# A change to a kernel

A Trainium2 kernel in raw Bass. Each change is traced through the code before it is run; then its result is given, and at the end why.

## The inputs

From the reference program:

~~~python
D_MODEL = 1024
BATCH = 1
SEQ = 512
DEPTH = 1
EPS = 1e-6
ROPE_THETA = 500000.0
ROT_FRAC = 4
GLA_HEADS = 4
GLA_DK = 64
GLA_DV = 128
GLA_GATE_RANK = 16
GLA_TAU = 16.0
GLA_CHUNK = 64
DSA_HEADS = 8
DSA_HD = 64
IDX_HEADS = 8
IDX_DIM = 64
DSA_TOPK_MAX = 256
Q_BLOCK = 128
N_GROUPS = 4
EXPERTS_PER_GROUP = 8
N_EXPERTS = N_GROUPS * EXPERTS_PER_GROUP
EXPERT_TOPK = 2
D_EXPERT = D_MODEL // 4
N_BRANCHES = 2
N_MOD = 6
GLA_QK = GLA_HEADS * GLA_DK
GLA_V = GLA_HEADS * GLA_DV
DSA_W = DSA_HEADS * DSA_HD
IDX_Q = IDX_HEADS * IDX_DIM
SPLIT_SIZES = (GLA_QK, GLA_QK, GLA_V, GLA_V, GLA_GATE_RANK,
               DSA_W, DSA_W, DSA_W, IDX_Q, IDX_DIM, IDX_HEADS,
               N_BRANCHES * D_MODEL)
D_IN = sum(SPLIT_SIZES)
kernel_name = "hybrid_gla_dsa_hmoe_block"
_drawn_inputs = setup_inputs
def setup_inputs(seed: int = 0) -> dict:
    key = jax.random.key(seed)
    ks = jax.random.split(key, 32)
    D = D_MODEL
    def nrm(k, shape, scale):
        return jax.random.normal(k, shape, jnp.float32) * scale
    def gain(k, n):
        return 1.0 + 0.02 * jax.random.normal(k, (DEPTH, n), jnp.float32)
    return {
        "x": nrm(ks[0], (BATCH, SEQ, D), 1.0),
        "c": nrm(ks[1], (BATCH, D), 1.0),
        "positions": jnp.broadcast_to(jnp.arange(SEQ, dtype=jnp.int32), (BATCH, SEQ)),
        "w_ada": nrm(ks[2], (DEPTH, D, N_MOD * D), 0.2 * D ** -0.5),
        "b_ada": nrm(ks[3], (DEPTH, N_MOD * D), 0.02),
        "g_pre_mix": gain(ks[4], D),
        "g_post_mix": gain(ks[5], D),
        "g_pre_ffn": gain(ks[6], D),
        "g_post_ffn": gain(ks[7], D),
        "w_in": nrm(ks[8], (DEPTH, D, D_IN), D ** -0.5),
        "w_gla_a2": nrm(ks[9], (DEPTH, GLA_GATE_RANK, GLA_QK), GLA_GATE_RANK ** -0.5),
        "b_gla_a": nrm(ks[10], (DEPTH, GLA_QK), 0.1),
        "g_gla_out": gain(ks[11], GLA_DV),
        "g_idx_k": gain(ks[12], IDX_DIM),
        "w_proj_gla": nrm(ks[13], (DEPTH, GLA_V, D), GLA_V ** -0.5),
        "w_proj_dsa": nrm(ks[14], (DEPTH, DSA_W, D), DSA_W ** -0.5),
        "w_out": nrm(ks[15], (DEPTH, D, D), D ** -0.5),
        "w_router_g": nrm(ks[16], (DEPTH, D, N_GROUPS), D ** -0.5),
        "b_router_g": nrm(ks[17], (DEPTH, N_GROUPS), 0.01),
        "w_router_e": nrm(ks[18], (DEPTH, D, N_EXPERTS), D ** -0.5),
        "b_router_e": nrm(ks[19], (DEPTH, N_EXPERTS), 0.01),
        "w_e_gate": nrm(ks[20], (DEPTH, N_EXPERTS, D, D_EXPERT), D ** -0.5),
        "w_e_up": nrm(ks[21], (DEPTH, N_EXPERTS, D, D_EXPERT), D ** -0.5),
        "w_e_down": nrm(ks[22], (DEPTH, N_EXPERTS, D_EXPERT, D), D_EXPERT ** -0.5),
    }
def setup_inputs(seed=0):
    import zlib
    import numpy as np
    out = dict(_drawn_inputs(seed))
    spreads = {}
    factors = {'g_pre_mix': 4.93,
     'g_post_mix': 8.0,
     'g_pre_ffn': 2.994,
     'g_post_ffn': 8.0,
     'b_gla_a': 5.221,
     'g_gla_out': 7.908,
     'g_idx_k': 6.909,
     'b_router_g': 5.991,
     'b_router_e': 5.545}
    for name, (base, spread) in spreads.items():
        noise = np.random.default_rng([zlib.crc32(name.encode()), seed]).standard_normal(out[name].shape)
        drawn = base * np.exp(spread * noise) if base else spread * noise
        out[name] = __import__('jax').numpy.asarray(drawn.astype(out[name].dtype))
    for name, factor in factors.items():
        out[name] = (out[name] * factor).astype(out[name].dtype)
    return out
~~~

## The kernel

This version passes the check below. Parts that the changes do not touch are left out, as marked.

~~~python
from contextlib import ExitStack
import numpy as np
import concourse.bass as bass
from concourse import mybir
ALU = mybir.AluOpType
ACT = mybir.ActivationFunctionType
F32 = mybir.dt.float32
F32R = mybir.dt.float32r
BF16 = mybir.dt.bfloat16
I32 = mybir.dt.int32
U32 = mybir.dt.uint32
AX = mybir.AxisListType
P = 128
D = 1024
SEQ = 512
TT = SEQ // P
KD = D // P
EPS = 1e-6
GLA_H, GLA_DK, GLA_DV, RANK = 4, 64, 128, 16
# ... lines 20 to 28 left out
PAIRS = HEADS // 2
SIZES = (256, 256, 512, 512, RANK, 512, 512, 512, 512, 64, 8, 2 * D)
OFF = [0] + [int(v) for v in np.cumsum(SIZES)]
(O_GQ, O_GK, O_GV, O_GG, O_GA, O_DQ, O_DK, O_DV, O_IQ, O_IK, O_IW, O_BG) = OFF[:12]
NS = RANK + 64 + 8
# ... lines 34 to 44 left out
NU = TT * PAIRS
# ... lines 46 to 52 left out
        self.full, self.free, self.at = full, free, {}
# ... lines 54 to 57 left out
def layer(nc, x, c, positions, w_ada, b_ada, g_pre_mix, g_post_mix, g_pre_ffn, g_post_ffn, w_in,
# ... lines 59 to 66 left out
    ada_v = w_ada[0].rearrange("(k p) n -> p k n", p=P)
# ... lines 68 to 73 left out
    with ExitStack() as ctx:
# ... lines 75 to 78 left out
        def rounded(name, n):
            return nc.alloc_sbuf_tensor_at(name + "_r", [P, n], F32R, offset=place[name])
# ... lines 81 to 99 stand in the diff
        xg = kv[:, 0:2048].rearrange("p (b n) -> p b n", b=2)
        h2g = kv[:, 2048:4096].rearrange("p (b k n) -> p b k n", b=2, k=KD)
        gqk = sb("gqk", [P, 4, SEQ])
        relu = gqk[:, 0:2, :]
        gvs = sb("gvs", [P, 4096])
        gv = gvs[:, 0:2048].rearrange("p (t n) -> p t n", t=TT)
        gs = gvs[:, 2048:4096].rearrange("p (t n) -> p t n", t=TT)
        mk_mem = sb("mk_mem", [P, TT * SEQ])
        mask = mk_mem[:, 0:(TT - 1) * SEQ].rearrange("p (t n) -> p t n", n=SEQ)
        kiT = mk_mem[:, (TT - 1) * SEQ:]
        sig_mem = sb("sig_mem", [P, 4096])
# ... lines 111 to 114 left out
        h2T = sig_mem[:, 2048:4096].rearrange("p (b k n) -> p b k n", b=2, k=KD)
        yb = sig_mem[:, 0:2048].rearrange("p (b n) -> p b n", b=2)
        ffn_in = gvs[:, 1312:1352].rearrange("p (a k) -> p a k", k=KD)
        gact = sig_mem[:, 2048:2560].rearrange("p (b n) -> p b n", b=2)
        aact = sig_mem[:, 2560:3072].rearrange("p (b n) -> p b n", b=2)
        actT = sig_mem[:, 3072:3584].rearrange("p (b k n) -> p b k n", b=2, k=2)
# ... lines 121 to 126 stand in the diff
        kN = gla_mem[:, 1536:1792]
        state = gla_mem[:, 1792:2048].rearrange("p (r n) -> p r n", r=2)
        oan = gla_mem[:, 2048:2560]
        gmb = gla_mem[:, 1024:2048]
        gfb = gla_mem[:, 2048:3072]
        w_small = gvs[:, 0:KD * NS].rearrange("p (k n) -> p k n", k=KD)
        ikw = gvs[:, KD * NS:(KD + TT) * NS].rearrange("p (t n) -> p t n", t=TT)
# ... lines 134 to 149 left out
        c32 = sb("c32", [P, KD, 32])
# ... lines 151 to 191 left out
        arena_r, gvs_r, gqk_r, qT_r, kv_r, qs_r, mk_r, sig_r, gla_r = (rounded(name, n) for name, n in (
            ("arena", 4 * WELEM), ("gvs", 4096), ("gqk", 2048), ("qT", 2048), ("kv", 4096), ("qs_mem", 4096), ("mk_mem", TT * SEQ), ("sig_mem", 4096), ("gla_mem", 3072)))
        qi_r, stage_r = qs_r[:, 0:2048], qs_r[:, 2048:4096]
# ... lines 195 to 210 stand in the diff
            if b:
                return qi_r[:, 1024 * part + n:1024 * part + n + size]
# ... lines 213 to 220 stand in the diff
        in_pair = lg[:, 0:2 * NPAIR].rearrange("p (w n) -> p w n", w=2)
        hi_ge = sig_mem[:, 896:896 + 2 * TT * (NOVP + 1)].rearrange("p (c n) -> p c n", c=2 * TT)
        hi_d = sig_mem[:, 3712:3712 + 2 * TT * NOVP].rearrange("p (c n) -> p c n", c=2 * TT)
# ... lines 224 to 247 left out
        ring_out = sem("ring_out")
# ... lines 249 to 251 left out
        hraw, h_ready = sem("hraw"), sem("h_ready")
# ... lines 253 to 255 left out
        ikw_in, ki_ready, wi_ready = sem("ikw_in"), sem("ki_ready"), sem("wi_ready")
        qiT_ready, kiT_ready, qT_ready, kT_ready, val_ready = (sem(n) for n in ("qiT_ready", "kiT_ready", "qT_ready", "kT_ready", "val_ready"))
        gaT_ready, z_in, zexp_ready, b_ready = (sem(n) for n in ("gaT_ready", "z_in", "zexp_ready", "b_ready"))
# ... lines 259 to 271 left out
        rss_ready, rms_ready, rsq_ready, x1_ready, xss_ready, xms_ready, xsq_ready, xn2_ready = (
            sem(n) for n in ("rss_ready", "rms_ready", "rsq_ready", "x1_ready", "xss_ready", "xms_ready", "xsq_ready", "xn2_ready"))
# ... lines 274 to 277 left out
        ada_in = [sem("ada_in0"), sem("ada_in1")]
# ... lines 279 to 290 left out
        hi_ready, lo_ready = sem("hi_ready"), sem("lo_ready")
# ... lines 292 to 294 left out
        items = [("ada", 0, q) for q in range(4)]
        items += [("in", O_IQ), ("in", O_DK), ("in", O_DQ), ("in", O_DV), ("in", O_GQ), ("in", O_GV), ("in", O_GG)]
        items += [("in", O_BG), ("in", O_BG + D), ("proj", 0), ("in", O_BG + 512), ("in", O_BG + D + 512), ("proj", 1)]
        items += [("out", 0), ("out", 1)]
        item_at = {it: n for n, it in enumerate(items)}
# ... lines 300 to 306 stand in the diff
            eng.wait_ge(ring_in[n % 4], 16 * (n // 4 + 1 + extra))
        def filled(eng, turn, name=None):
            name = name or where[turn]
            eng.wait_ge(bank[name].full, bank[name].at[turn] + 1)
            return ps[name], bank[name].free
        @block.tensor
        def _(pe):
# ... lines 314 to 331 left out
            nc.tensor.matmul(g[:, 0:228], ones[0:1, :], rows[:, :], start=True, stop=True).then_inc(bank["G"].full, 1)
# ... lines 333 to 339 left out
            def ada(grp):
# ... lines 341 to 343 left out
                for k in range(KD):
                    it = ("ada", grp, k // 2)
                    if k % 2 == 0:
                        ring_wait(pe, it)
# ... lines 348 to 351 left out
                    if k % 2 == 1:
                        last.then_inc(ring_out, 1)
                pe.wait_ge(ring_out, item_at[("ada", grp, 3)] + 1)
                pe.sem_inc(full, 1)
            def ada_step(m):
                grp, k = 1 + m // KD, m % KD
                pe.wait_ge(ada_in[m % 2], 16 * (m // 2 + 1))
                if k == 0:
                    take("O", ("ada", grp))
# ... lines 361 to 367 stand in the diff
                    pe.wait_ge(ada_out, m + 1)
                    pe.sem_inc(bank["O"].full, 1)
# ... lines 370 to 377 left out
            def inproj(it, tt):
                if it in splits:
                    return inproj_split(it, tt)
                ring_wait(pe, it)
# ... lines 382 to 387 stand in the diff
                    pe.wait_ge(full, bank[where[(it, tt)]].at[(it, tt)] + 1)
                    pe.sem_inc(ring_out, 1)
            def split_matmul(acc, lhs, rhs, start, stop):
# ... lines 391 to 420 stand in the diff
                    pe.sem_inc(ring_out, 1)
            nstage = [0]
            def turn_stage(what, tt):
                pe.wait_ge(stage_roped, nstage[0] + 1)
                t, full = take_next("T", (what, tt))
                for cb in range(4):
# ... lines 427 to 443 stand in the diff
                ada_step(TT + tt)
# ... lines 445 to 464 left out
            for n in range(3 * PAIRS):
                index_scores(1 + n // PAIRS, n % PAIRS)
                if n in (1, 3):
# ... lines 468 to 471 left out
                    nc.tensor.matmul(z[:, :], a2[:, r * P:(r + 1) * P], gaT[:, :], start=True, stop=True).then_inc(bank["G"].full, 1)
# ... lines 473 to 488 left out
            def attn_out(u):
# ... lines 490 to 505 left out
                last.then_inc(bank["O"].full, 1)
            def gla_scores(ch):
# ... lines 508 to 513 left out
                for r in range(2):
                    for i in range(NB):
                        for hh in range(2):
                            lo = 64 * hh
# ... lines 518 to 521 left out
            def gla_out(ch):
# ... lines 523 to 527 left out
                for r in range(2):
                    for hh in range(2):
                        h, lo = 2 * r + hh, 64 * hh
# ... lines 531 to 574 left out
            def branches(n, tt):
                split_wait(("proj", n))
                w = parts(("proj", n), KD)
                for b, key in enumerate(("g", "q")):
                    split_wait(key)
                    src = parts(key, 4)
# ... lines 581 to 584 left out
                if tt == TT - 1:
                    pe.wait_ge(full, bank[where[("y", n, tt, 1)]].at[("y", n, tt, 1)] + 1)
                    pe.sem_inc(ring_out, 1)
# ... lines 588 to 605 left out
            def x1_turn(tt):
                for half in range(2):
                    pe.wait_ge(x1_ready, 2 * tt + half + 1)
# ... lines 609 to 613 left out
            def router_bias():
# ... lines 615 to 619 left out
                last.then_inc(bank["G"].full, 1)
            def router(tt):
# ... lines 622 to 626 left out
                last.then_inc(bank["G"].full, 1)
            def out_proj(tt):
                for n in range(2):
                    split_wait(("out", n))
# ... lines 631 to 642 left out
                if tt == TT - 1:
                    pe.wait_ge(full, bank[where[("out", tt, 1)]].at[("out", tt, 1)] + 1)
                    pe.sem_inc(ring_out, 2)
            def ranks(tt):
# ... lines 647 to 651 left out
                last.then_inc(bank["O"].full, 1)
# ... lines 653 to 714 left out
            def turn_act(j, b):
                pe.wait_ge(act_ready, j + 1)
                pe.wait_ge(bank["O"].free, base["O"] + j)
                for q in range(2):
                    last = nc.tensor.transpose(ps["O"][:, q * P:(q + 1) * P], aact[:, b, q * P:(q + 1) * P], ident[:, :])
                last.then_inc(bank["O"].full, 1)
# ... lines 721 to 755 left out
        def _(sp):
            for tt in range(TT):
                sp.dma_start(x_in[:, tt, :], x_v[:, tt, :]).then_inc(ld_x[tt], 16)
            vecs = (g_pre_mix, g_pre_ffn, g_post_mix, g_post_ffn)
            for n, v in enumerate(vecs):
                sp.dma_start(vrows[8 * n:8 * n + 8, :], v[0].rearrange("(k p) -> k p", p=P)).then_inc(ld_vec, 16)
            sp.dma_start(vrows[32:34, :], b_gla_a[0].rearrange("(k p) -> k p", p=P)).then_inc(ld_vec, 16)
            sp.dma_start(vrows[34:42, :], c[0].rearrange("(k p) -> k p", p=P)).then_inc(ld_vec, 16)
            sp.dma_start(vrows[42:90, :], b_ada[0].rearrange("(k p) -> k p", p=P)).then_inc(ld_vec, 16)
# ... lines 765 to 771 stand in the diff
                    sp.dma_start(dst.rearrange("p (k n) -> p k n", k=2), ada_v[:, 2 * q:2 * q + 2, grp * 2048:(grp + 1) * 2048]).then_inc(s, 16)
                elif it[0] == "in":
                    sp.dma_start(dst.rearrange("p (k n) -> p k n", k=KD), win_v[:, :, it[1]:it[1] + 512]).then_inc(s, 16)
                elif it[0] == "proj":
                    w = dst.rearrange("p (b k n) -> p b k n", b=2, k=4)
                    for b, src in enumerate((pg_v, pd_v)):
                        sp.dma_start(w[:, b, :, :], src[:, :, it[1] * 512:(it[1] + 1) * 512]).then_inc(s, 16)
                else:
# ... lines 780 to 789 stand in the diff
                if n == 8:
                    sp.dma_start(w_rt[:, :, 0:GROUPS], w_router_g[0].rearrange("(k p) n -> p k n", p=P)).then_inc(ld_rt, 16)
                    sp.dma_start(w_rt[:, :, GROUPS:], w_router_e[0].rearrange("(k p) n -> p k n", p=P)).then_inc(ld_rt, 16)
            def gate_up(z, q, e):
                for n, src in enumerate((weg_v, weu_v)):
                    dst = gu_sets[z][q][:, 2048 * n:2048 * (n + 1)]
                    sp.dma_start(dst, src[bass.ds(e, 1), :, :].rearrange("a p n -> p (a n)")).then_inc(we_in[z], 16)
            def down(z, q, e):
                sp.dma_start(down_sets[z][q], wed_v[bass.ds(e, 1), :, :].rearrange("a p n -> p (a n)")).then_inc(wd_in[z], 16)
            def experts(z, e0, e1_, g=None, g_turn=None, turn=None):
                if g is not None:
                    sp.wait_ge(bank[g].full, moe_base[g] + g_turn)
                gate_up(z, 0, e0)
                gate_up(z, 1, e1_)
                if turn is not None:
# ... lines 805 to 818 stand in the diff
                experts(j % 3, 2 * j, 2 * j + 1, MOE_G[(j - 3) % 2], (j - 3) // 2 + 1, j - 2)
            sp.wait_ge(route_ready, 1)
            n_ov = sp.value_load(ovi[0:1, NOV:NOV + 1], min_val=0, max_val=NOV // 2)
            with sp.If(n_ov > 0):
                with sp.Fori(0, n_ov) as v:
# ... lines 824 to 826 left out
            sp.wait_ge(y_stored[1], 16 * NPAIR // 2)
            sp.wait_ge(y_stored[0], 16 * (NPAIR // 2 + n_ov))
            for tt in range(TT):
                sp.dma_start(yc[:, tt, :, :], y_dram.rearrange("(w t p) n -> t p w n", w=2, p=P)[tt]).then_inc(yc_in[tt], 16)
            for tt in range(TT):
                sp.wait_ge(fin_ready, tt + 1)
                sp.dma_start(out_v[:, tt, :], x1(tt)).then_inc(out_done, 16)
            sp.wait_ge(out_done, 16 * TT)
        @block.gpsimd
        def _(pool):
            def step(ins):
                pstep_n[0] += 1
                ins.then_inc(pstep, 1)
                pool.wait_ge(pstep, pstep_n[0])
# ... lines 841 to 887 left out
            for n, src in enumerate((g_pre_ffn[0], b_ada[0, 3 * D:4 * D], b_ada[0, 4 * D:5 * D], mod_dram[0], mod_dram[1])):
                pool.dma_start(ffn_in[:, n, :], src.rearrange("(p k) -> p k", p=P)).then_inc(ld_ffn, 16)
            def gla_exponents(ch):
# ... lines 891 to 893 left out
                for r in range(2):
# ... lines 895 to 897 left out
                    pool.tensor_tensor(expo[:, r, 0:512].rearrange("p (i s) -> p i s", i=NB), ref.broadcast_to([P, NB, P]),
                                       b.unsqueeze(1).broadcast_to([P, NB, P]), ALU.subtract).then_inc(ex_sub, 1)
                    pool.tensor_tensor(expo[:, r, 512:640].rearrange("p (i t) -> p i t", i=NB), b3, ref.broadcast_to([P, NB, BLK]),
                                       ALU.subtract).then_inc(ex_sub, 1)
            pool.wait_ge(b_ready, 2 * TT)
# ... lines 903 to 961 left out
        def _(act):
            scratch = kv[:, 0:D]
            for tt in range(TT):
                act.wait_ge(ld_x[tt], 16)
                nc.scalar.activation(scratch[:, 0:D], x_in[:, tt, :], ACT.Square, accum_out=st[:, tt:tt + 1]).then_inc(ss_ready, 1)
# ... lines 967 to 974 left out
            for k in range(0, KD, 2):
                t, free = filled(act, ("x", k))
                nc.scalar.copy(hT[:, k, :], t[:, :]).then_inc(free, 1)
                act.wait_ge(free, bank[where[("x", k)]].at[("x", k)] + 1)
                act.sem_inc(hraw, 1)
            def mod_row(grp):
# ... lines 981 to 985 left out
                nc.scalar.copy(mrow[:, :], a[:, :]).then_inc(mrow_ready, 1)
                act.wait_ge(mrow_ready, grp + 1)
                act.sem_inc(free, 1)
# ... lines 989 to 1009 stand in the diff
            def to_stage(turn):
# ... lines 1011 to 1014 left out
                nc.scalar.copy(stage[:, n % 4, :], a[:, :]).then_inc(stage_in, 1)
# ... lines 1016 to 1019 left out
            def spread(turn, dst, done):
                t, free = filled(act, turn)
                nc.scalar.copy(dst, t[:, :].rearrange("p (c n) -> p c n", c=4)).then_inc(done, 1)
# ... lines 1023 to 1027 left out
                act.wait_ge(ada_out, m - 1)
                ada_load(m)
# ... lines 1030 to 1037 stand in the diff
                ada_next(TT + tt + 2)
            t, free = filled(act, "ki")
            nc.scalar.copy(kiT, t[:, :]).then_inc(kiT_ready, 1)
# ... lines 1041 to 1043 left out
            nc.scalar.copy(gaT[:, :], t[0:RANK, :]).then_inc(gaT_ready, 1)
# ... lines 1045 to 1049 left out
            def do_dv(tt):
                spread(("dq", tt), qT[:, :, tt * P:(tt + 1) * P], qT_ready)
                a, free = filled(act, (("in", O_DV), tt))
                nc.scalar.copy(val[:, tt, :], a[:, :]).then_inc(val_ready, 1)
# ... lines 1054 to 1056 left out
            for n in range(3 * PAIRS):
# ... lines 1058 to 1072 left out
                    nc.scalar.activation(zz[:, 2, :, :], zz[:, 1, :, :], ACT.Ln, bias=1.0).then_inc(zexp_ready, 1)
                if n + 2 < KD:
# ... lines 1075 to 1080 stand in the diff
                act.wait_ge(done, count)
                act.sem_inc(free, 1)
            fill = [lambda cb=cb: simple((("in", O_GQ), cb), gqk[:, cb, :], gqk_ready, cb + 1, scale=GLA_DK ** -0.5 if cb < 2 else 1.0) for cb in range(4)]
            fill += [lambda tt=tt: simple((("in", O_GV), tt), gv[:, tt, :], gv_ready, tt + 1) for tt in range(TT)]
            fill += [lambda tt=tt: simple((("in", O_GG), tt), gs[:, tt, :], gs_in, tt + 1, func=ACT.Silu) for tt in range(TT)]
# ... lines 1086 to 1091 left out
            def gla_exp(ch):
                act.wait_ge(ex_in, ch + 1)
                nc.scalar.activation(expo[:, :, 0:640], expo[:, :, 0:640], ACT.Exp, scale=1.0 / TAU).then_inc(ex_exp, 1)
                b = bT[:, :, ch * P:(ch + 1) * P]
# ... lines 1096 to 1102 stand in the diff
                    r = h // 2
                    nc.scalar.activation(gscr, o[:, r * P:(r + 1) * P], ACT.Square, accum_out=st[:, 16 + h:17 + h]).then_inc(oss_ready, 1)
# ... lines 1105 to 1107 left out
            for u in range(NU + 1):
# ... lines 1109 to 1123 left out
                if u:
                    v = u - 1
# ... lines 1126 to 1131 stand in the diff
                    act.wait_ge(pT_ready[0], v + 1)
                    act.sem_inc(free, 1)
                    o, free = filled(act, ("att", v), "O")
                    nc.scalar.copy(qT[:, vp, vq * P:(vq + 1) * P], o[:, 0:P]).then_inc(ob_ready, 1)
                    act.wait_ge(ob_ready, v + 1)
                    act.sem_inc(free, 1)
                if not odd and 0 <= ch < TT:
                    t, free = filled(act, ("kN", ch))
                    if ch:
                        filled(act, ("state", ch - 1))
# ... lines 1142 to 1151 stand in the diff
            act.wait_ge(oa_ready, TT)
            filled(act, ("gm", 0), "G")
            filled(act, ("gm", 1), "O")
            split_hi("g")
# ... lines 1156 to 1173 stand in the diff
            def out_squares(tt, n):
                a, _ = filled(act, ("out", tt, n))
# ... lines 1176 to 1180 left out
            def squares(tt):
                act.wait_ge(x1_ready, 2 * tt + 2)
                if tt + 2 < TT:
                    act.dma_start(xres[:, tt % 2, :], x_v[:, tt + 2, :]).then_inc(ld_xr[tt % 2], 16)
                nc.scalar.activation(scratch[:, 0:D], x1(tt), ACT.Square, accum_out=st[:, 33:34]).then_inc(xss_ready, 1)
                act.wait_ge(xss_ready, tt + 1)
            def turned(tt):
# ... lines 1188 to 1190 left out
                nc.scalar.copy(h2T[:, tt % 2, 4:8, :], t[:, :].rearrange("p (k n) -> p k n", k=4)).then_inc(h2T_ready[1], 1)
# ... lines 1192 to 1199 left out
            def shifted(dst, src, k, done):
                return nc.scalar.activation(dst, src, ACT.Identity, bias=shift2[:, k:k + 1], scale=scale2[:, k:k + 1]).then_inc(done, 1)
            act.wait_ge(h2m_ready, 1)
            def mix_copy(tt):
                if tt == 1:
                    act.wait_ge(ring_out, item_at[("proj", 1)] + 1)
                if tt >= 2:
                    filled(act, ("out", tt - 2, 1))
                for half in range(2):
                    t, _ = filled(act, ("mix", tt, half))
                    nc.scalar.copy(mixT(tt % 2, 0, 512 * half, 512), t[:, :]).then_inc(mixT_ready[0], 1)
            mix_copy(0)
            mix_copy(1)
            act.wait_ge(ring_out, item_at[("proj", 1)] + 1)
# ... lines 1214 to 1231 left out
            for n in range(2):
                g, free = filled(act, ("gf", n), f"A{n}")
                nc.scalar.copy(gfb[:, n * 512:(n + 1) * 512], g[:, :]).then_inc(free, 1)
# ... lines 1235 to 1243 left out
            def act_taken(j, b):
                act.wait_ge(bank["O"].full, moe_base["O"] + j + 1)
                nc.scalar.copy(actT[:, b, :, :], ps["O"][:, 0:DE].rearrange("p (k n) -> p k n", k=2)).then_inc(actT_ready, 1)
                act.wait_ge(actT_ready, j + 1)
                act.sem_inc(bank["O"].free, 1)
            def y_right(j, b, stores):
# ... lines 1250 to 1252 left out
                nc.scalar.copy(yb[:, b, 512:1024], ps["A1"][:, :]).then_inc(yb_act, 1)
# ... lines 1254 to 1292 left out
        def _(dve):
            dn = [0]
            def step(ins):
                dn[0] += 1
                ins.then_inc(dstep, 1)
                dve.wait_ge(dstep, dn[0])
# ... lines 1299 to 1315 left out
            for bits in (2 ** 8, 2 ** 18, None):
                part = round(rest * bits) / bits if bits else rest
# ... lines 1318 to 1321 left out
            rsqrt_in(st[:, 4:8], st[:, 0:4], D).then_inc(rs_ready, 1)
# ... lines 1323 to 1327 left out
            V.tensor_tensor(c32[:, :, :], vT[:, 34:42].unsqueeze(2).broadcast_to([P, KD, 32]), cs[:, :].unsqueeze(2).broadcast_to([P, KD, 32]), ALU.mult).then_inc(c32_ready, 1)
# ... lines 1329 to 1347 left out
            step(V.scalar_tensor_tensor(scale1[:, :], modT[:, 0, 8:16], 1.0, vT[:, 0:8], ALU.add, ALU.mult))
            for k in range(KD):
# ... lines 1350 to 1367 stand in the diff
            step(V.tensor_reduce(st[:, 44:48], ik, AX.X, ALU.add))
            step(V.tensor_scalar(st[:, 44:48], st[:, 44:48], 1.0 / 64, None, ALU.mult))
            mu = st[:, 44:48].unsqueeze(2).broadcast_to([P, TT, 64])
            step(V.tensor_tensor(ik, ik, mu, ALU.subtract))
            step(V.tensor_tensor(kin[:, :, 0, :], ik, ik, ALU.mult))
            step(V.tensor_reduce(st[:, 48:52], kin[:, :, 0, :], AX.X, ALU.add))
            V.tensor_scalar(wi[:, :, :], ikw[:, :, RANK + 64:NS], 8 ** -0.5, None, ALU.mult).then_inc(wi_ready, 1)
# ... lines 1375 to 1381 left out
            step(V.tensor_tensor(kin[:, :, 1, HALF:ROT], ki[:, :, 0:HALF], rope[:, 3, :, :], ALU.mult))
            step(V.tensor_tensor(ki[:, :, 0:HALF], ki[:, :, 0:HALF], rope[:, 2, :, :], ALU.mult))
# ... lines 1384 to 1389 stand in the diff
                step(V.max(m8[:, :], work))
                step(V.match_replace(work, m8[:, :], work, TAKEN))
# ... lines 1392 to 1400 left out
            for n in range(3 * PAIRS):
# ... lines 1402 to 1404 left out
                for hh in range(2):
                    h = 2 * hp + hh
                    dve.wait_ge(relu_ready, 2 * n + hh + 1)
                    if h == 0:
                        ins = V.tensor_scalar(acc, relu[:, hh, 0:w], wi[:, tq, 0:1], None, ALU.mult)
                    else:
                        ins = V.scalar_tensor_tensor(acc, relu[:, hh, 0:w], wi[:, tq, h:h + 1], acc, ALU.mult, ALU.add)
                    ins.then_inc(relu_used, 1)
# ... lines 1413 to 1427 left out
                if n == 8:
                    dve.wait_ge(zexp_ready, 2)
                    for r in range(2):
                        step(V.scalar_tensor_tensor(zz[:, 3, r, :], zz[:, 0, r, :], 0.0, zz[:, 2, r, :], ALU.min, ALU.subtract))
                        for ch in range(TT):
                            cut = slice(ch * P, (ch + 1) * P)
# ... lines 1434 to 1439 stand in the diff
            step(V.scalar_tensor_tensor(scale2[:, :], scale2[:, :], 1.0, ffn_in[:, 0, :], ALU.add, ALU.mult))
# ... lines 1441 to 1495 left out
            for u in range(NU + 1):
                tq, hp = u // PAIRS, u % PAIRS
# ... lines 1498 to 1503 stand in the diff
                        if u >= 2:
                            filled(dve, ("p", u - 2, hh))
                        hidden = causal0[:, :] if tq == 0 else mask[:, tq - 1, 0:w]
                        step(V.tensor_tensor_reduce(out=prob[:, u % 2, hh, 0:w], in0=s[:, 0:w], in1=hidden, scale=1.0, scalar=-3e38,
# ... lines 1508 to 1513 left out
                    for hh in range(2):
                        dve.wait_ge(p_exp, 2 * u + hh + 1)
                        step(V.reciprocal(sm[:, hh, z + 3:z + 4], sm[:, hh, z + 2:z + 3]))
                        V.tensor_scalar(prob[:, u % 2, hh, 0:w], prob[:, u % 2, hh, 0:w], sm[:, hh, z + 3:z + 4], None, ALU.mult).then_inc(p_ready, 1)
# ... lines 1518 to 1524 left out
                if u:
# ... lines 1526 to 1528 left out
                    if v >= 2:
                        filled(dve, ("att", v - 2), "O")
                    V.tensor_copy(probT[:, v % 2, 1, 0:m], t[:, 0:m]).then_inc(pT_ready[1], 1)
                    dve.wait_ge(pT_ready[1], v + 1)
# ... lines 1533 to 1543 stand in the diff
            def gate_take(tag, dst):
                for n, name in enumerate(("G", "O")):
# ... lines 1546 to 1554 stand in the diff
                    dve.wait_ge(sig_ready, n * 2 * TT + ab * TT + tt + 1)
                    a, free = filled(dve, ("y", n, tt, ab))
                    step(V.tensor_tensor(sig[:, ab, tt, :], a[:, :], sig[:, ab, tt, :], ALU.mult))
# ... lines 1558 to 1573 left out
            def shifted(dst, src, k, done):
                return V.tensor_scalar(dst, src, scale2[:, k:k + 1], shift2[:, k:k + 1], ALU.mult, ALU.add).then_inc(done, 1)
            def out_scaled(tt, n):
                a, free = filled(dve, ("out", tt, n))
                dve.wait_ge(rss_ready, 2 * tt + n + 1)
                if n:
                    step(V.tensor_tensor(st[:, 28:29], st[:, 28:29], st[:, 29:30], ALU.add))
                    rsqrt_in(st[:, 30:31], st[:, 28:29], D).then_inc(rms_ready, 1)
                step(V.tensor_tensor(x1(tt)[:, n * 512:(n + 1) * 512], a[:, :], gmb[:, n * 512:(n + 1) * 512], ALU.mult))
                dve.sem_inc(free, 1)
            def residual(tt):
# ... lines 1585 to 1587 left out
                for n in range(2):
                    part = slice(n * 512, (n + 1) * 512)
                    V.scalar_tensor_tensor(x1(tt)[:, part], x1(tt)[:, part], st[:, 32:33], xres[:, tt % 2, part], ALU.mult, ALU.add).then_inc(x1_ready, 1)
# ... lines 1591 to 1595 left out
            def norm_x1(tt):
                dve.wait_ge(xss_ready, tt + 1)
                rsqrt_in(st[:, 34:35], st[:, 33:34], D).then_inc(xms_ready, 1)
# ... lines 1599 to 1604 left out
            def mix_copy(tt):
                if tt >= 2:
                    filled(dve, ("out", tt - 2, 1))
                for half in range(2):
                    t, free = filled(dve, ("mix", tt, half))
                    dve.wait_ge(mixT_ready[0], 2 * tt + half + 1)
                    V.tensor_tensor(mixT(tt % 2, 1, 512 * half, 512), t[:, :], mixT(tt % 2, 0, 512 * half, 512), ALU.subtract).then_inc(mixT_ready[1], 1)
# ... lines 1612 to 1765 left out
            for tt in range(TT):
# ... lines 1767 to 1770 left out
                rsqrt_in(st[:, 41:42], st[:, 40:41], D).then_inc(fsq_in, 1)
# ... lines 1772 to 1798 left out
~~~

## The check

Each version is built for the chip and then run in the instruction-level simulator with its race detector on. The run must end, and the outputs must be finite and agree with the reference within bounds. A version can fail by a data race, a semaphore race, a deadlock, NaN or inf, wrong values, a read of memory that it has not written, or a refusal by the build. The simulator fills memory that was never written with NaN and refuses most reads of bytes that still belong to an earlier tile.

## Change 1, to the kernel above

~~~diff
--- before.py
+++ after.py
@@ -81,19 +81,14 @@
         def sem(name):
             return ctx.enter_context(nc.semaphore(name))
         arena = sb("arena", [P, 4 * WELEM])
-        ring = arena[:, 0:4 * 4096].rearrange("p (s n) -> p s n", s=4)
-        hT = arena[:, 16384:20480].rearrange("p (k n) -> p k n", k=KD)
-        prob = arena[:, 20480:22528].rearrange("p (b h n) -> p b h n", b=2, h=2)
-        probT = arena[:, 22528:24576].rearrange("p (b h n) -> p b h n", b=2, h=2)
-        adab = arena[:, 20480:24576].rearrange("p (b n) -> p b n", b=2)
         yc = arena[:, 0:8192].rearrange("p (t w n) -> p t w n", t=TT, w=2)
-        wexp = arena[:, :].rearrange("p (s n) -> p s n", s=4)
         qs_mem = sb("qs_mem", [P, 4096])
         qi_mem, stage_mem = qs_mem[:, 0:2048], qs_mem[:, 2048:4096]
         qiT = qi_mem.rearrange("p (c n) -> p c n", c=4)
         expo = qi_mem[:, 0:1792].rearrange("p (r n) -> p r n", r=2)
         qT = sb("qT", [P, PAIRS, SEQ])
         kv = sb("kv", [P, 4096])
+        hT = kv[:, :].rearrange("p (k n) -> p k n", k=KD)
         kT = kv[:, 0:2048].rearrange("p (c n) -> p c n", c=PAIRS)
         val = kv[:, 2048:4096].rearrange("p (t n) -> p t n", t=TT)
         mix = kv[:, :].rearrange("p (t n) -> p t n", t=TT)
@@ -121,6 +116,8 @@
         stage = stage_mem.rearrange("p (s n) -> p s n", s=4)
         xres = stage_mem.rearrange("p (b n) -> p b n", b=2)
         diag = stage_mem[:, 0:D]
+        prob = stage_mem.rearrange("p (b h n) -> p b h n", b=2, h=2)
+        probT = sig_mem[:, 2048:4096].rearrange("p (b h n) -> p b h n", b=2, h=2)
         gla_mem = sb("gla_mem", [P, 3072])
         bT = gla_mem[:, 0:1024].rearrange("p (r n) -> p r n", r=2)
         scT = gla_mem[:, 1024:1536].rearrange("p (h n) -> p h n", h=4)
@@ -195,16 +192,22 @@
         spots = {0: 0, 1: 4096, 2: 8192, 3: 12288, "H": 16384, "B": 20480}
         area = {key: arena[:, n:n + 4096] for key, n in spots.items()}
         area_r = {key: arena_r[:, n:n + 4096] for key, n in spots.items()}
-        area_r["G"] = gvs_r[:, :]
         g_all, q_all = (v[:, :, :].rearrange("p a n -> p (a n)") for v in (gqk, qT))
-        splits = {key: (area[raw], area_r[lo], area_r[hi]) for key, raw, lo, hi in (
-            (("in", O_DK), 1, 1, 3), ("h", "H", "G", "B"), (("proj", 0), 1, 1, 3), (("in", O_BG + 512), 2, 2, "H"), (("in", O_BG + D + 512), 0, 0, 3),
-            (("proj", 1), 1, 1, 2), (("out", 0), "H", "H", "B"), (("out", 1), 3, 3, "G"))}
+        adab = [q_all, gvs[:, 2048:4096]]
+        ada_spot = (0, 1, "H", "B")
+        split_order = [("in", O_DK), ("in", O_DQ), ("in", O_DV), ("in", O_GQ), ("in", O_GV), ("in", O_GG), ("in", O_BG), ("in", O_BG + D),
+                       ("proj", 0), ("in", O_BG + 512), ("in", O_BG + D + 512), ("proj", 1), ("out", 0), ("out", 1)]
+        home = {key: ((0, 1), (3, 2))[n % 2] for n, key in enumerate(split_order)}
+        home[("out", 0)], home[("out", 1)] = ("H", "B"), (0, 1)
+        splits = {key: (area[lo], area_r[lo], area_r[hi]) for key, (lo, hi) in home.items()}
+        splits["h"] = (kv[:, :], area_r["H"], area_r["B"])
         splits["g"], splits["q"] = (g_all, gqk_r[:, :], qi_r), (q_all, qT_r[:, :], stage_r)
-        h_first = ([gqk_r[:, P * TT * k:P * TT * (k + 1)] for k in range(4)] + [qT_r[:, P * TT * k:P * TT * (k + 1)] for k in range(4)],
-                   kv_r[:, :].rearrange("p (k n) -> p k n", k=KD))
-        split_at = {key: n for n, key in enumerate(["h_first", ("in", O_DK), "h", ("proj", 0), "g", "q", ("in", O_BG + 512), ("in", O_BG + D + 512),
-                                                    ("proj", 1), ("out", 0), ("out", 1)])}
+        split_at = {key: 4 * n for n, key in enumerate(["h"] + split_order[:9] + ["g", "q"] + split_order[9:])}
+        in_units = [("in", O_GV), ("in", O_GG), ("in", O_BG), ("in", O_BG + D)]
+        hi_units, lo_units = ((0,), (1, 2), (3,), ()), ((), (0,), (1, 2), (3,))
+        dv, gq = ("in", O_DV), ("in", O_GQ)
+        hi_index = {4: [(dv, 0)], 5: [(dv, 1), (dv, 2)], 6: [(dv, 3)], 9: [(gq, 0), (gq, 1)], 10: [(gq, 2), (gq, 3)]}
+        lo_index = {5: [(dv, 0)], 6: [(dv, 1), (dv, 2)], 7: [(dv, 3)], 10: [(gq, 0)], 11: [(gq, 1), (gq, 2), (gq, 3)]}
         def parts(key, k):
             return [v.rearrange("p (k n) -> p k n", k=k) for v in (splits[key][2], splits[key][1])]
         def mixT(b, part, n, size):
@@ -213,8 +216,8 @@
             return mk_r[:, 1024 * part + n:1024 * part + n + size]
         def x1(tt):
             return (g_all if tt < 2 else q_all)[:, D * (tt % 2):D * (tt % 2 + 1)]
-        gu_sets = [[wexp[:, 2 * z + q, 0:4096] for q in range(2)] for z in range(2)] + [[gvs[:, :], qs_mem[:, :]]]
-        down_sets = [[wexp[:, 2 * z + q, 4096:6144] for q in range(2)] for z in range(2)] + [[mk_mem[:, :], gla_mem[:, 0:2048]]]
+        gu_sets = [[gvs[:, :], area[3]], [area[0], area[1]], [area["H"], area["B"]]]
+        down_sets = [[area[2][:, 0:2048], area[2][:, 2048:4096]], [mk_mem[:, :], qs_mem[:, 0:2048]], [qs_mem[:, 2048:4096], gla_mem[:, 0:2048]]]
         lo_hot = kv_r[:, 3072:4096].rearrange("p (t w n) -> p t w n", t=TT, w=2)
         hi_hot = gla_r[:, 2048:2304].rearrange("p (t w a n) -> p t w a n", t=TT, w=2, a=2)
         rtmp2 = rtmp_mem[:, 64:128].rearrange("p (w e) -> p w e", w=2)
@@ -300,7 +303,7 @@
         def slot_of(it):
             if it in splits:
                 return splits[it][0]
-            return ring[:, item_at[it] % 4, :]
+            return area[ada_spot[it[2]] if it[0] == "ada" else 2]
         def ring_wait(eng, it):
             n = item_at[it]
             extra = sum(1 for m, o in enumerate(items[:n + 1]) if m % 4 == n % 4 and o[0] == "proj")
@@ -361,7 +364,7 @@
                     where[("ada", grp)] = "O"
                 o = ps["O"]
                 for j in range(4):
-                    last = nc.tensor.matmul(o[32 * j:32 * j + 32, :], c32[:, k, :], adab[:, m % 2, j * 512:(j + 1) * 512],
+                    last = nc.tensor.matmul(o[32 * j:32 * j + 32, :], c32[:, k, :], adab[m % 2][:, j * 512:(j + 1) * 512],
                                             start=(k == 0), stop=(k == KD - 1))
                 last.then_inc(ada_out, 1)
                 if k == KD - 1:
@@ -382,6 +385,8 @@
                 a, full = take_next("A", (it, tt))
                 w = slot_of(it).rearrange("p (k n) -> p k n", k=KD)
                 for k in range(KD):
+                    if tt == 0:
+                        pe.wait_ge(h_ready, k + 1)
                     last = nc.tensor.matmul(a[:, :], hT[:, k, tt * P:(tt + 1) * P], w[:, k, :], start=(k == 0), stop=(k == KD - 1))
                 last.then_inc(full, 1)
                 if tt == TT - 1:
@@ -391,30 +396,29 @@
                 nc.tensor.matmul(acc, lhs[0], rhs[0], start=start, stop=False)
                 nc.tensor.matmul(acc, lhs[0], rhs[1], start=False, stop=False)
                 return nc.tensor.matmul(acc, lhs[1], rhs[0], start=False, stop=stop)
-            def split_wait(key):
-                pe.wait_ge(hi_ready, split_at[key] + 1)
-                pe.wait_ge(lo_ready, split_at[key] + 1)
+            def split_wait(key, pieces=4):
+                pe.wait_ge(hi_ready, split_at[key] + pieces)
+                pe.wait_ge(lo_ready, split_at[key] + pieces)
             def inproj_split(it, tt):
-                first = it == ("in", O_DK)
-                split_wait("h_first" if first else "h")
-                split_wait(it)
-                w = parts(it, KD)
-                def h(k):
-                    hi, lo = (h_first[1][:, k, :], h_first[0][k]) if first else (v[:, k, :] for v in parts("h", KD))
-                    return hi[:, tt * P:(tt + 1) * P], lo[:, tt * P:(tt + 1) * P]
+                if it == ("in", O_DK):
+                    split_wait("h")
+                w, h = parts(it, KD), parts("h", KD)
                 a, full = take_next("A", (it, tt))
                 for k in range(KD):
-                    last = split_matmul(a[:, :], h(k), [v[:, k, :] for v in w], k == 0, k == KD - 1)
+                    if tt == 0 and k % 2 == 0:
+                        split_wait(it, k // 2 + 1)
+                    last = split_matmul(a[:, :], [v[:, k, tt * P:(tt + 1) * P] for v in h], [v[:, k, :] for v in w], k == 0, k == KD - 1)
                 last.then_inc(full, 1)
                 if tt == TT - 1:
                     pe.wait_ge(full, bank[where[(it, tt)]].at[(it, tt)] + 1)
                     pe.sem_inc(ring_out, 1)
             def inproj_T(it, cb):
-                ring_wait(pe, it)
+                w, h = parts(it, KD), parts("h", KD)
                 a, full = take_next("A", (it, cb))
-                w = slot_of(it).rearrange("p (k n) -> p k n", k=KD)
                 for k in range(KD):
-                    last = nc.tensor.matmul(a[:, :], w[:, k, cb * P:(cb + 1) * P], hT[:, k, :], start=(k == 0), stop=(k == KD - 1))
+                    if cb == 0 and k % 2 == 0:
+                        split_wait(it, k // 2 + 1)
+                    last = split_matmul(a[:, :], [v[:, k, cb * P:(cb + 1) * P] for v in w], [v[:, k, :] for v in h], k == 0, k == KD - 1)
                 last.then_inc(full, 1)
                 if cb == 3:
                     pe.wait_ge(full, bank[where[(it, cb)]].at[(it, cb)] + 1)
@@ -427,17 +431,15 @@
                     last = nc.tensor.transpose(t[:, cb * P:(cb + 1) * P], stage[:, nstage[0] % 4, cb * P:(cb + 1) * P], ident[:, :])
                 last.then_inc(full, 1)
                 nstage[0] += 1
+            for tt in range(TT):
+                inproj(("in", O_IQ), tt)
+                ada_step(tt)
             pe.wait_ge(ld_small, 32)
             for tt in range(TT):
                 a, full = take_next("A", ("small", tt))
                 for k in range(KD):
-                    if tt == 0:
-                        pe.wait_ge(h_ready, k + 1)
                     last = nc.tensor.matmul(a[:, 0:NS], hT[:, k, tt * P:(tt + 1) * P], w_small[:, k, :], start=(k == 0), stop=(k == KD - 1))
                 last.then_inc(full, 1)
-            for tt in range(TT):
-                inproj(("in", O_IQ), tt)
-                ada_step(tt)
             for tt in range(TT):
                 inproj(("in", O_DK), tt)
                 turn_stage("iq", tt)
@@ -765,7 +767,7 @@
             def load(n):
                 it = items[n]
                 if n >= 4:
-                    sp.wait_ge(ring_out, {7: 6, 8: 7, 9: 8, 15: 13, 16: 14, 17: 15, 18: 16}.get(n, n - 3))
+                    sp.wait_ge(ring_out, {4: 1, 5: 2, 6: 3, 18: 16}.get(n, n - 1))
                 dst, s = slot_of(it), ring_in[n % 4]
                 if it[0] == "ada":
                     grp, q = it[1:]
@@ -780,10 +782,10 @@
                     sp.dma_start(dst.rearrange("p (k n) -> p k n", k=KD), wo_v[:, :, it[1] * 512:(it[1] + 1) * 512]).then_inc(s, 16)
             for n in range(4):
                 load(n)
+            load(4)
+            load(5)
             sp.dma_start(w_small[:, :, 0:RANK], win_v[:, :, O_GA:O_GA + RANK]).then_inc(ld_small, 16)
             sp.dma_start(w_small[:, :, RANK:NS], win_v[:, :, O_IK:O_IK + 72]).then_inc(ld_small, 16)
-            load(4)
-            load(5)
             sp.dma_start(a2[:, :], w_gla_a2[0]).then_inc(ld_a2, 16)
             for n in range(6, len(items)):
                 load(n)
@@ -805,14 +807,17 @@
                     sp.wait_ge(bank["A1"].full, moe_base["A1"] + turn)
                 down(z, 0, e0)
                 down(z, 1, e1_)
+            gate_up(0, 0, 0)
             sp.wait_ge(ring_out, item_at[("proj", 1)] + 1)
-            experts(0, 0, 1)
+            gate_up(0, 1, 1)
+            down(0, 0, 0)
+            down(0, 1, 1)
             sp.wait_ge(ring_out, len(items))
             experts(1, 2, 3)
             gate_up(2, 0, 4)
+            gate_up(2, 1, 5)
+            sp.wait_ge(x1_ready, 2 * TT)
             down(2, 0, 4)
-            sp.wait_ge(x1_ready, 2 * TT)
-            gate_up(2, 1, 5)
             sp.wait_ge(xss_ready, TT)
             down(2, 1, 5)
             for j in range(3, NPAIR):
@@ -989,21 +994,17 @@
                 if grp:
                     act.dma_start(mod_dram[grp - 1].rearrange("(j n) -> j n", j=2), mrow[64 * (2 - grp):64 * (3 - grp):32, :]).then_inc(mod_stored, 16)
             mod_row(0)
-            def split_hi(key):
+            def split_hi(key, q=None):
                 src, _, hi = splits[key]
-                nc.scalar.copy(hi, src).then_inc(hi_ready, 1)
+                part = slice(None) if q is None else slice(1024 * q, 1024 * (q + 1))
+                nc.scalar.copy(hi[:, part], src[:, part]).then_inc(hi_ready, 4 if q is None else 1)
             def ada_load(m):
-                act.dma_start(adab[:, m % 2, :], ada_v[:, m % KD, (1 + m // KD) * 2048:(2 + m // KD) * 2048]).then_inc(ada_in[m % 2], 16)
+                act.dma_start(adab[m % 2], ada_v[:, m % KD, (1 + m // KD) * 2048:(2 + m // KD) * 2048]).then_inc(ada_in[m % 2], 16)
             for m in range(2):
                 ada_load(m)
-            for tt in range(TT):
-                a, free = filled(act, ("small", tt))
-                nc.scalar.copy(ikw[:, tt, :], a[:, 0:NS]).then_inc(ikw_in, 1)
-                act.wait_ge(ikw_in, tt + 1)
-                act.sem_inc(free, 1)
+            act.wait_ge(ring_out, 4)
             act.wait_ge(h_ready, KD)
-            nc.scalar.copy(h_first[1], hT).then_inc(hi_ready, 1)
-            act.wait_ge(ring_out, 4)
+            split_hi("h")
             ring_wait(act, ("in", O_DK))
             split_hi(("in", O_DK))
             nst = [0]
@@ -1030,8 +1031,17 @@
             for tt in range(TT):
                 to_stage((("in", O_IQ), tt))
                 ada_next(tt + 2)
+            for tt in range(TT):
+                a, free = filled(act, ("small", tt))
+                nc.scalar.copy(ikw[:, tt, :], a[:, 0:NS]).then_inc(ikw_in, 1)
+                act.wait_ge(ikw_in, tt + 1)
+                act.sem_inc(free, 1)
             act.wait_ge(lnv_ready, 1)
             nc.scalar.activation(st[:, 56:60], st[:, 52:56], ACT.Sqrt).then_inc(lnq_ready, 1)
+            act.wait_ge(ring_out, item_at[("in", O_IQ)] + 1)
+            ring_wait(act, ("in", O_DQ))
+            split_hi(("in", O_DQ))
+            act.wait_ge(lo_ready, split_at["h"] + 4)
             for tt in range(TT):
                 spread(("iq", tt), qiT[:, :, tt * P:(tt + 1) * P], qiT_ready)
                 to_stage((("in", O_DK), tt))
@@ -1075,6 +1085,10 @@
                     ada_next(KD + n + 2)
                 if n in WITH_PRODUCT:
                     fill.pop(0)()
+                for key, q in hi_index.get(n, ()):
+                    if q == 0:
+                        ring_wait(act, key)
+                    split_hi(key, q)
             def simple(turn, dst, done, count, **kw):
                 a, free = filled(act, turn)
                 nc.scalar.activation(dst, a[:, :], kw.get("func", ACT.Copy), scale=kw.get("scale", 1.0)).then_inc(done, 1)
@@ -1096,7 +1110,7 @@
                 nc.scalar.activation(expo[:, :, 640:768], b, ACT.Exp, scale=1.0 / TAU).then_inc(ex_exp, 1)
                 for r in range(2):
                     nc.scalar.activation(expo[:, r, 768:896], b[:, r, :], ACT.Exp, bias=bend[:, r:r + 1], scale=-1.0 / TAU).then_inc(ex_exp, 1)
-            gscr = stage_mem[:, 0:P]
+            gscr = gla_mem[:, 2560:2560 + P]
             def gla_squares(ch):
                 for h in range(GLA_H):
                     o, _ = filled(act, ("o", ch), "GO"[h % 2])
@@ -1126,6 +1140,8 @@
                     vq, vp = v // PAIRS, v % PAIRS
                     m = (vq + 1) * P
                     t, free = filled(act, ("p", v, 0))
+                    if v == 0:
+                        act.wait_ge(b_ready, 2 * TT)
                     if v >= 2:
                         filled(act, ("att", v - 2), "O")
                     nc.scalar.copy(probT[:, v % 2, 0, 0:m], t[:, 0:m]).then_inc(pT_ready[0], 1)
@@ -1142,10 +1158,13 @@
                     nc.scalar.copy(kN[:, :], t[:, 0:256]).then_inc(kN_ready, 1)
                     act.wait_ge(kN_ready, ch + 1)
                     act.sem_inc(free, 1)
+                for q in hi_units[u % 4] if u < NU else ():
+                    key = in_units[u // 4]
+                    if q == 0:
+                        ring_wait(act, key)
+                    split_hi(key, q)
             scratch = gla_mem[:, 0:D]
-            split_hi("h")
             sigmoid(0, 1, 0)
-            act.wait_ge(ring_out, item_at[("in", O_BG)] + 1)
             ring_wait(act, ("proj", 0))
             split_hi(("proj", 0))
             sigmoid(0, 1, 1)
@@ -1156,18 +1175,14 @@
             split_hi("q")
             sigmoid(0, 1, 2)
             sigmoid(0, 1, 3)
-            act.wait_ge(ring_out, item_at[("in", O_BG + D)] + 1)
-            act.wait_ge(lo_ready, split_at["h"] + 1)
             ring_wait(act, ("in", O_BG + 512))
             split_hi(("in", O_BG + 512))
-            for ab, (used, key) in enumerate(((("proj", 0), ("in", O_BG + D + 512)), (("in", O_BG + 512), ("proj", 1)))):
+            for ab, key in enumerate((("in", O_BG + D + 512), ("proj", 1))):
                 sigmoid(1, ab, 0)
-                act.wait_ge(ring_out, item_at[used] + 1)
                 ring_wait(act, key)
                 split_hi(key)
                 for tt in range(1, TT):
                     sigmoid(1, ab, tt)
-            act.wait_ge(ring_out, item_at[("in", O_BG + D + 512)] + 1)
             for n in range(2):
                 ring_wait(act, ("out", n))
                 split_hi(("out", n))
@@ -1350,18 +1365,12 @@
                 if k % 2 == 0:
                     dve.wait_ge(hraw, k // 2 + 1)
                 V.tensor_scalar(hT[:, k, :], hT[:, k, :], scale1[:, k:k + 1], modT[:, 0, k:k + 1], ALU.mult, ALU.add).then_inc(h_ready, 1)
-            def split_lo(key):
+            def split_lo(key, q=None):
                 src, lo, hi = splits[key]
-                dve.wait_ge(hi_ready, split_at[key] + 1)
-                V.tensor_tensor(lo, src, hi, ALU.subtract).then_inc(lo_ready, 1)
-            dve.wait_ge(hi_ready, split_at["h_first"] + 1)
-            dve.wait_ge(h_ready, KD)
-            for n, lo in enumerate((gqk_r, qT_r)):
-                ins = V.tensor_tensor(lo[:, :].rearrange("p (k n) -> p k n", k=4), hT[:, 4 * n:4 * n + 4, :], h_first[1][:, 4 * n:4 * n + 4, :], ALU.subtract)
-                if n:
-                    ins.then_inc(lo_ready, 1)
-                else:
-                    step(ins)
+                part = slice(None) if q is None else slice(1024 * q, 1024 * (q + 1))
+                dve.wait_ge(hi_ready, split_at[key] + (4 if q is None else q + 1))
+                V.tensor_tensor(lo[:, part], src[:, part], hi[:, part], ALU.subtract).then_inc(lo_ready, 4 if q is None else 1)
+            split_lo("h")
             split_lo(("in", O_DK))
             dve.wait_ge(ikw_in, TT)
             ik = ikw[:, :, RANK:RANK + 64]
@@ -1384,6 +1393,7 @@
             step(V.tensor_tensor(ki[:, :, HALF:ROT], ki[:, :, HALF:ROT], rope[:, 2, :, :], ALU.mult))
             step(V.tensor_tensor(ki[:, :, 0:ROT], ki[:, :, 0:ROT], kin[:, :, 1, 0:ROT], ALU.add))
             V.tensor_copy(kin[:, :, 1, :], ki).then_inc(ki_ready, 1)
+            split_lo(("in", O_DQ))
             queue = []
             def topk_round(tq, w):
                 work = mask[:, tq - 1, 0:w]
@@ -1434,6 +1444,8 @@
                             V.tensor_tensor_scan(bT[:, r, cut], ones[:, :], zz[:, 3, r, cut], 0.0, ALU.mult, ALU.add).then_inc(b_ready, 1)
                 if n in (3, 10):
                     mod_take(1 + n // 10)
+                for key, q in lo_index.get(n, ()):
+                    split_lo(key, q)
             dve.wait_ge(ld_ffn, 16 * 5)
             step(V.tensor_tensor(shift2[:, :], ffn_in[:, 3, :], ffn_in[:, 1, :], ALU.add))
             step(V.tensor_tensor(scale2[:, :], ffn_in[:, 4, :], ffn_in[:, 2, :], ALU.add))
@@ -1498,6 +1510,8 @@
                 w = (tq + 1) * P
                 z = 4 * (u % 2)
                 ch, odd = (u - GLA_AT) // 2, (u - GLA_AT) % 2
+                if u == 0:
+                    filled(dve, ("dq", TT - 1))
                 if u < TT * PAIRS:
                     for hh in range(2):
                         s, free = filled(dve, ("att", u), f"S{hh}")
@@ -1533,11 +1547,8 @@
                     dve.sem_inc(free, 1)
                 if not odd and 0 <= ch < TT:
                     gla_mask(ch)
-            def split_h_lo():
-                dve.wait_ge(hi_ready, split_at["h"] + 1)
-                filled(dve, ("o", TT - 1), "O")
-                src, lo, hi = splits["h"]
-                V.tensor_tensor(lo, src, hi, ALU.subtract).then_inc(lo_ready, 1)
+                for q in lo_units[u % 4] if u < NU else ():
+                    split_lo(in_units[u // 4], q)
             def diagonal():
                 V.tensor_tensor(diag[:, :].rearrange("p (k n) -> p k n", k=KD), ident[:, :].unsqueeze(1).broadcast_to([P, KD, P]),
                                 gatev[:, 0, :].unsqueeze(2).broadcast_to([P, KD, P]), ALU.mult).then_inc(gd_ready, 1)
@@ -1546,9 +1557,8 @@
                     g, free = filled(dve, (tag, n), name)
                     step(V.tensor_copy(dst[:, n * 512:(n + 1) * 512], g[:, :]))
                     dve.sem_inc(free, 1)
-            filled(dve, ("dq", TT - 1))
+            filled(dve, ("p", NU - 1, 0))
             diagonal()
-            split_h_lo()
             gate_take("gm", gmb)
             def mixing(n, tt):
                 for ab in range(2):
~~~

### Trace

1. Hunks in diff order.
   - Views: `hT` moves to all of `kv`. `prob` goes to `stage_mem`, `probT` to `sig_mem[2048:4096]`. `ring` and `wexp` go.
   - Splits: `adab` becomes `q_all` and `gvs[2048:4096]`. `home` alternates (0,1) and (3,2), raw = lo area. `split_at` counts four per key.
   - Experts: new `gu_sets` and `down_sets`.
   - PE: `h_ready` waits move to IQ; piecewise `split_wait`; DQ, DV, GQ, GV, GG, BG and BG+D are split; "small" follows IQ.
   - SP: new `ring_out` thresholds, earlier `gate_up(0,0,0)`, reordered set 2.
   - ACT: split pieces, "small" moved, `gscr` at `gla_mem[2560:2688]`, a `b_ready` wait, several `ring_out` waits removed.
   - DVE: split pieces, `filled(dve, ("dq", TT-1))` at u = 0, `split_h_lo` removed.

2. Do the loads overwrite live weights? Items: 0–3 ada, 4 IQ, 5 DK, 6 DQ, 7 DV, 8 GQ, 9 GV, 10 GG, 11 BG, 12 BG+D, 13 proj0, 14 BG+512, 15 BG+D+512, 16 proj1, 17 out0, 18 out1.
   - Ada items sit at 0, 1, H, B. Load 4 (IQ) goes to unused area 2.
   - Load 5 (DK) goes to area 0 at count 2; ada item 0 left at count 1. Load 6 (DQ) goes to unused area 3.
   - Load 7 (DV) goes to 0 at count 6, with DK finished. Load 8 goes to 3 at 7, with DQ finished. Middle: load 12 goes to 3 at 11, with GG finished.
   - Load 15 goes to 0 at 14, with proj0 finished. Load 16 goes to 3 at 15, with BG+512 finished.
   - Load 17 goes to H at 16, when the last user of h, BG+D+512, is finished. Load 18 goes to 0 at 16, whose last user is that same item.

3. Are hi areas free when ACT writes them? DK hi is area 1, behind `act.wait_ge(ring_out, 4)`. DQ hi is area 2, behind `item_at[("in", O_IQ)] + 1`. Every later key up to proj1 uses the same pair as the key two before, and its load already waited for that key, so `ring_wait` carries the order: BG+512 hi in area 2 follows BG+D through load 14's count 13. Out0 hi in B and out1 hi in area 1 follow count 16. The removed waits are covered.

4. Ring semaphore values: item 13 waits 16*(3+1+1) = 80, from loads 1, 5, 9 and two DMAs of 13. Item 16 waits 96, from 0, 4, 8, 12 and two. Item 17 waits 96, from five earlier increments and its own. Load n+4 follows consumption of item n, so no two loads of one semaphore are in flight. No foreign increment can satisfy a wait.

5. `split_at` order is h, DK, DQ, DV, GQ, GV, GG, BG, BG+D, proj0, g, q, BG+512, BG+D+512, proj1, out0, out1. ACT issues hi in that order: DV at n 4–6, GQ at n 9–10, the units at u 0–15, then the tail. Printed DVE lo pieces match; the tail lo calls are left out. Full splits add 4 and pieces add 1, giving h 4, DK 8, DQ 12, DV 16. The Trainium skill's overview gives increments of 1 for compute and 16 for DMA. Is `then_inc(hi_ready, 4)` refused? The semaphore is one engine's counter, but no printed line decides this; it remains a small build risk.

6. `hT` in `kv`: ACT's square `scratch` is `kv[:, 0:D]`, covering k = 0 and 1. ACT writes it before its own copies, with `act.wait_ge(ss_ready, tt + 1)` between. The printed mod path ends in `h_ready` after `hraw`. `kT` later overwrites 0:2048: ACT holds `act.wait_ge(lo_ready, split_at["h"] + 4)` for DVE's read, and PE's IQ and small reads precede the DK work whose results are spread. H and B still hold ada items 2 and 3 until `ring_out` 4, which ACT awaits; DVE's lo inherits it through `hi_ready`.

7. `adab`: DMA 0 fills `q_all`, DMA 1 `gvs[2048:4096]`. `w_small` uses 0:704, `ikw` 704:1056 and `ffn_in` 1312:1352, so they are disjoint. Reuse waits `ada_out, m - 1`. The last load is m = 15, from n = 5. `qT` is written in `do_dv`, after DV, whose last lo piece comes at n = 7; the calling lines are left out. `gs` comes with GG at later u. Other early users of `qT` are not printed.

8. Startup deadlock? PE runs IQ tt 0–3 with ada steps, then small. ACT loads ada 0 and 1, splits h and DK, stages IQ 0–3, then frees small, matching the bank turns. `ada_next(tt + 2)` needs `ada_out` tt+1, already issued by PE. DVE does h lo and DK lo, then awaits `ikw_in`. ACT's `lnv_ready` wait comes after small. DQ hi needs load 6, at count 3. No cycle.

9. Attention units: at u = 0 ACT awaits GV, load 9, count 8, which is DV finished. At u = 4 GG needs count 9 (GQ), at u = 8 BG needs 10 (GV), at u = 12 BG+D needs 11 (GG). This fits four products per key. DVE lo 0 at u = 1 needs hi 0 from u = 0; lo 3 at u = 3 needs hi 3 from u = 2. PE's exact placement is left out; these counts give no cycle.

10. `prob` in stage: DVE at u = 0 waits for the last dq transpose, so PE has read `stage`, after ACT and roping. At the end `filled(dve, ("p", NU - 1, 0))`, plus DVE's own take of the other transpose at u = NU, precedes `diagonal()`. ACT's `stage_r` write for q follows both gm turns, which read `diag`.

11. `probT` in `sig_mem`: are the gate exponent buffers still read? ACT waits `b_ready, 2 * TT` at v = 0, and DVE's scans precede its copies. Sigmoid(0,1,0) writes 2048 and up after ACT has taken ("att", NU-1), whose completion ends PE's probT reads. `gscr` at 2560 is past `oan`'s end at 2560.

12. Removing `split_h_lo` drops the ("o", TT-1) wait. `gmb` overlaps `kN` and `state`; `gate_take` waits for the gm turn. PE starts and completes matmuls in program order, as the Trainium skill's TensorE page states, so o precedes gm if issued first; the issuing lines are left out.

13. Experts: `gate_up(0,0,0)` fills `gvs` after load 18's count 16. That implies proj0, which needs g split after `oa_ready`, so `gv` and `gs` are finished. Area 3 and area 2 wait for proj1. Areas 0, 1, H, B, `mk_mem` and `qs_mem[0:2048]` wait for all items, which ends the `mixT` reads. The stage half waits `x1_ready`, ending `xres`; gla waits `xss_ready`.

14. Shapes: each area is 4096 wide, B ends at 24576, and each down half is 2048. `parts` returns hi then lo; `inproj_T` gives a 128-column stationary and a 512-column moving operand. All are legal, and the three-product sum keeps accuracy, while IQ stays unsplit.

15. No printed line yields a fault. The riskiest new access is `probT` over the gate buffer, closed by `act.wait_ge(b_ready, 2 * TT)`; next is `kT` over `hT`, closed by the `lo_ready` wait. What remains is hidden early use of `qT` or `gvs`. The forecast is a pass.

Verdict before the run: it passes the check (chance of passing: 77 in 100).

### Result

The version passed the check. It also gave the right result on a Trainium2 chip.

## Why change 1 passed

A near version failed with a semaphore race:

~~~text
SemaphoreRace: SP (I-3775) increments semaphore 127:ring_in1 from 16 to 32 and is not ordered after PE (I-121)'s wait for it >= 16, which can be met by SP (I-3769) (incremented it to 16) and also by this update: on hardware the wait may pass after either.
~~~

From that version to this one:

~~~diff
--- before.py
+++ after.py
@@ -768,5 +768,5 @@
                 it = items[n]
                 if n >= 4:
-                    sp.wait_ge(ring_out, {4: 1, 5: 1, 6: 3, 18: 16}.get(n, n - 1))
+                    sp.wait_ge(ring_out, {4: 1, 5: 2, 6: 3, 18: 16}.get(n, n - 1))
                 dst, s = slot_of(it), ring_in[n % 4]
                 if it[0] == "ada":
~~~

Item 1 (ada) and item 5 (DK) share `ring_in[1]` through `s = slot_of(it), ring_in[n % 4]`. PE waits for 16 on it before item 1, and load 5 raises it from 16 to 32. That increment must come after PE's wait or after load 1's increment, which the wait counts. The new entry `5: 2` gives the first: item 0 makes `ring_out` 1, and item 1 makes it 2 through `last.then_inc(ring_out, 1)`, on a matmul behind `ring_wait(pe, it)`.

The near version had `5: 1`. DK's bytes were safe even then, because its raw area is area 0, which item 0 leaves at count 1. The semaphore was not safe: item 1's wait was unordered with the second increment, and so was load 1's increment, which that wait counts. The message says so: SP's update "from 16 to 32 and is not ordered after PE (I-121)'s wait for it >= 16". The wait's item, item 1, follows from the arithmetic. So a threshold here has to satisfy both the area's last reader and the semaphore's previous waiter, or for the latter the increments that it counted.

The other loads hold too: load 4 waits for 1, load 6 for 3, load 7 for 6, load 18 for 16, and the rest for n - 1, always at least the n - 3 that covers item n - 4. The rule on unordered increments comes from the message. The thresholds come from the code.

The trace in hindsight. The forecast was right. Step 4 decided it: "Load n+4 follows consumption of item n" is the exact property that the near version lacked at load 5. Step 2 alone would not have done it, since area 0 is free at count 1. Step 15 ranked `probT` and `kT` as the riskiest accesses and did not name the ring threshold.



The result settles the doubt in step 5: `then_inc(hi_ready, 4)` was accepted by the build and the simulator, and the chip run was right. Steps 7, 9, 11 and 12 leaned on left-out lines: the calls of `do_dv`, PE's placement of the products, the layouts behind the gate buffer and `sigmoid`, and the issue of the gm turns. The pass shows no fault there, without showing which line closes each.

To carry over. When ring loads are given new areas and new wait thresholds, check each threshold twice: against the last reader of the area, and against the wait for the previous load that increments the same semaphore, or the increments which that wait counts.
